# A change to a kernel

A Trainium2 kernel in raw Bass. Each change is traced through the code before it is run; then its result is given, and at the end why.

## The inputs

From the reference program:

~~~python
D_MODEL = 1024
BATCH = 1
SEQ = 256
DEPTH = 1
CTX_LEN = 256
GRID_W = 64
GLA_HEADS = 4
GLA_DK = 128
GLA_DV = 256
GLA_RANK = 16
GLA_TAU = 16.0
GLA_CHUNK = 64
GLA_QK = GLA_HEADS * GLA_DK
GLA_V = GLA_HEADS * GLA_DV
RET_HEADS = 4
RET_DK = 128
RET_DV = 256
RET_CHUNK = 128
RET_QK = RET_HEADS * RET_DK
RET_V = RET_HEADS * RET_DV
ROPE_BASE = 10000.0
N_GROUPS = 4
EXPERTS_PER_GROUP = 8
N_EXPERTS = N_GROUPS * EXPERTS_PER_GROUP
TOP_K = 2
EXPERT_FF = 256
MOE_BLOCK = 128
NORM_EPS = 1e-6
IN_SPLITS = (GLA_QK, GLA_QK, GLA_V, GLA_V, GLA_RANK, GLA_RANK,
             RET_QK, RET_QK, RET_V, RET_V, D_MODEL, D_MODEL)
IN_WIDTH = sum(IN_SPLITS)
HEAD_DIM = 64
ROPE_THETA = 10000.0
EPS = 1e-6
ATTN_SCALE = HEAD_DIM ** -0.5
Q_BLOCK = 128
DSA_HEADS = 8
DSA_Q_RANK = 256
DSA_KV_RANK = 128
IDX_HEADS = 8
IDX_DIM = 64
IDX_SCALE = IDX_HEADS ** -0.5 * IDX_DIM ** -0.5
DSA_TOPK_MAX = 256
NSA_HEADS = 8
NSA_KV_HEADS = 2
NSA_GROUP = NSA_HEADS // NSA_KV_HEADS
CMP_BLOCK = 32
def setup_inputs(seed=0):
    out = dict(first_inputs(seed))
    for name, value in second_inputs(seed + 1).items():
        if name != "x":
            out[name + "_2"] = value
    return out
def setup_inputs(seed=0):
    import zlib
    import numpy as np
    out = dict(_drawn_inputs(seed))
    spreads = {}
    factors = {'b_router_group': 8.0,
     'b_router_expert': 2.759,
     'norm1_g_2': 2.772,
     'dsa_cq_g_2': 3.261,
     'dsa_ckv_g_2': 8.0,
     'idx_k_ln_g_2': 3.867,
     'idx_k_ln_b_2': 4.706,
     'dsa_qn_g_2': 8.0,
     'dsa_kn_g_2': 8.0,
     'nsa_cmp_pe_2': 8.0,
     'nsa_qn_g_2': 8.0,
     'nsa_kn_g_2': 8.0,
     'norm2_g_2': 8.0,
     'mem_norm_g_2': 8.0,
     'xq_norm_g_2': 8.0,
     'xk_norm_g_2': 8.0,
     'norm3_g_2': 9.602}
    for name, (base, spread) in spreads.items():
        noise = np.random.default_rng([zlib.crc32(name.encode()), seed]).standard_normal(out[name].shape)
        drawn = base * np.exp(spread * noise) if base else spread * noise
        out[name] = __import__('jax').numpy.asarray(drawn.astype(out[name].dtype))
    for name, factor in factors.items():
        out[name] = (out[name] * factor).astype(out[name].dtype)
    return out
~~~

## The kernel

This version passes the check below. Parts that the changes do not touch are left out, as marked.

~~~python
import numpy as np
import concourse.bass as bass
from concourse import mybir
from contextlib import ExitStack
F32 = mybir.dt.float32
U32 = mybir.dt.uint32
ALU = mybir.AluOpType
ACT = mybir.ActivationFunctionType
AX = mybir.AxisListType
P = 128
L = 256
NT = L // P
D = 1024
KD = D // P
# ... lines 15 to 17 left out
EPS = 1e-6
GROUPS, PER_GROUP = 4, 8
EXPERTS, FF = 32, 256
PAIRS = EXPERTS // 2
CAP = 64
CT = CAP // NT
QUADS = PAIRS // 2
# ... lines 25 to 36 left out
RING = 6
# ... lines 38 to 115 left out
def plan():
# ... lines 117 to 159 left out
    sums.extend(["rt", "rank"])
    moe_at, moe_sums = len(freed), len(sums)
    for i in range(1, PAIRS, 2):
# ... lines 163 to 190 left out
SUMS, FREED, MOE_AT, MOE_SUMS = plan()
NO = {name: n for n, name in enumerate(SUMS)}
X_AT = NO["xkT1"] + 1
RAW = {"xk": (0, 0, 0), "rt": (4, 2, 2), "pj": (8, 5, 7), "xq": (12, 7, 9), "ff": (16, 11, 13)}
ADA_AT = len(FREED) + MOE_RING
def program(nc, stream, cdram, coldram, rowdram, biasdram, x, ctxt, cvec, wlr_d, wr_d, mem, wukv_d, out):
# ... lines 197 to 200 left out
    with st:
        def sb(name, shape):
            return st.enter_context(nc.sbuf_tensor(name, shape, F32))
        def sem(name):
            return st.enter_context(nc.semaphore(name))
        ring = sb("ring", [P, RING, TW])
# ... lines 207 to 214 left out
        rM = sb("rM", [P, 2])
# ... lines 216 to 218 left out
        ss = sb("ss", [P, 4])
        ms = sb("ms", [P, 4])
        rt = sb("rt", [P, 4])
        rs = sb("rs", [P, 4])
# ... lines 223 to 240 left out
        sp = sb("sp", [P, NT, 4])
# ... lines 242 to 262 left out
        QK, V, ST, FA, LC, LL, CX, SC, GT = 0, 4096, 8192, 12288, 14336, 16384, 18432, 24576, 25600
        xr = region(FA, 4, D)
        junk = region(ST, D)
        junk0 = region(QK + 512, D)
# ... lines 267 to 288 left out
        g1bc, g2bc = region(V, D), region(V + 1024, D)
# ... lines 290 to 292 left out
        hlat = region(ST + 2048, NT, D)
        xn2 = region(QK, NT, D)
# ... lines 295 to 301 left out
        ysb = region(LC + 2560, D)
# ... lines 303 to 312 left out
        memx = region(QK + 2048, NT, D)
# ... lines 314 to 321 left out
        R = region(17920, NT, 36, HD)
# ... lines 323 to 348 left out
        OA = region(0, NT, D)
        oT2 = region(2048, KD, L)
        xn3 = region(4608, NT, D)
        hT3 = region(FA, KD, L)
        qx, qxT = region(22528, NT, 512), region(23552, XH, L)
        xP = [region(24576, 512), region(25088, 512)]
        xPT = [region(25600, 512), region(26112, 512)]
        qsq = region(2048, NT * XH, XD)
        ox = region(0, NT, 512)
        oxT = region(1024, XH, L)
        ffh = region(LC, 32, L)
        bank = [st.enter_context(nc.psum_tensor(f"bank{k}", [P, 512], F32)) for k in range(8)]
        X, Y = bank[4], bank[5]
        O = [bank[6], bank[7]]
        acc = bank[4:8]
        tile_loaded = [sem(f"tile_loaded{k}") for k in range(RING)]
        tables_in, consts_in, x_in, out_done = sem("tables_in"), sem("consts_in"), sem("x_in"), sem("out_done")
        cv_in, cols_in, small_in = sem("cv_in"), sem("cols_in"), sem("small_in")
        rows_in, reload_in, bias_in, nfin_in = sem("rows_in"), sem("reload_in"), sem("bias_in"), sem("nfin_in")
        sum_ready, sum_taken = sem("sum_ready"), sem("sum_taken")
        ada_ready, rows_ready, adaT_ready, mod_ready = sem("ada_ready"), sem("rows_ready"), sem("adaT_ready"), sem("mod_ready")
        ada_in, xv_ready = [sem("ada_low_in"), sem("ada_high_in")], sem("xv_ready")
        x_ready, x_act, x_dve, sc_zero = sem("x_ready"), sem("x_act"), sem("x_dve"), sem("sc_zero")
        own_in = sem("own_in")
        sc_ready = sem("sc_ready")
        squares, means, roots, normed = sem("squares"), sem("means"), sem("roots"), sem("normed")
        lr_ones, rows_zero = sem("lr_ones"), sem("rows_zero")
        la_ready, ctxk_ready = sem("la_ready"), sem("ctxk_ready")
        factors, scores, scores_taken, values, values_taken = (
            sem("factors"), sem("scores"), sem("scores_taken"), sem("values"), sem("values_taken"))
        head_var, head_root, og_ready = sem("head_var"), sem("head_root"), sem("og_ready")
        gbc_ready, mod2_ready, y_done, res_done = sem("gbc_ready"), sem("mod2_ready"), sem("y_done"), sem("res_done")
        rt_sub, rt_exp, rt_dv, rt_ev = sem("rt_sub"), sem("rt_exp"), sem("rt_dv"), sem("rt_ev")
        oh_ready, over_ready, xn_ready, r0_ready = sem("oh_ready"), sem("over_ready"), sem("xn_ready"), sem("r0_ready")
        class Round:
            def __init__(self, tag):
                self.g_done, self.u_done = sem(tag + "gates_done"), sem(tag + "ups_done")
                self.xg_ready, self.xg_taken = sem(tag + "gathered"), sem(tag + "gathered_taken")
                self.t_ready, self.t_taken = sem(tag + "turned"), sem(tag + "turned_taken")
                self.y_ready, self.y_taken = sem(tag + "downs_done"), sem(tag + "downs_taken")
                self.p_ready, self.pw_ready = sem(tag + "places"), sem(tag + "weighted")
                self.sil_ready, self.hid_ready = sem(tag + "silus"), sem(tag + "hidden")
                self.added = sem(tag + "added")
        main, more = Round("moe_"), Round("more_")
        main.ahead, more.ahead = 0, 2
        moved = sem("moved")
        spare_loaded = [sem(f"spare_loaded{k}") for k in range(RING)]
        more_loaded = [sem(f"more_loaded{k}") for k in range(RING)]
        more_spare = [sem(f"more_spare{k}") for k in range(RING)]
# ... lines 398 to 413 left out
        act_step, dve_step = sem("act_step"), sem("dve_step")
        block = st.enter_context(nc.Block())
        @block.sync
        def _(sp):
            def load(t):
                if t >= RING:
                    kind, n = FREED[t - RING]
                    sp.wait_ge({"sum": sum_ready, "xv": xv_ready, "g": main.g_done, "u": main.u_done,
                                "y": main.y_ready, "ffo": ffo_done}[kind], n)
                at = t if t < MOE_AT + MOE_RING else t + MOE_RING
                sp.dma_start(ring[:, t % RING, :], stream[at]).then_inc(tile_loaded[t % RING], 16)
            def load_spare(s):
                sp.dma_start(spare[s], stream[MOE_AT + s]).then_inc(spare_loaded[s], 16)
            sp.dma_start(memx, mem.rearrange("b (i p) d -> p (b i) d", p=P)).then_inc(mem_in, 16)
            def load_ada(h):
                for g in range(4):
                    sp.dma_start(ada1[4 * h + g], stream[ADA_AT + 4 * h + g]).then_inc(ada_in[h], 16)
            branches = MOE_AT - 12
# ... lines 432 to 437 stand in the diff
                if t == branches + 1:
                    sp.wait_ge(sum_ready, NO["m7"] + 1)
                    load_spare(0)
                if t == branches + 5:
                    sp.wait_ge(sum_ready, NO["ot7"] + 1)
                    load_spare(1)
                    sp.wait_ge(values_taken, 8)
                    load_spare(2)
            sp.wait_ge(y_done, 8)
            for s in range(3, RING):
                load_spare(s)
            for s in range(RING):
                kind, n = FREED[MOE_AT + s - RING]
                assert kind == "sum"
                sp.wait_ge(sum_ready, n)
                p = (MOE_AT + s) % RING
                sp.dma_start(ring[:, p, :], stream[MOE_AT + RING + s]).then_inc(tile_loaded[p], 16)
            with sp.Fori(1, QUADS) as q:
                for h in range(2):
                    for s in range(RING):
                        if s < 4:
                            sp.wait_ge((main.g_done, main.u_done)[s // 2], q * 2 + (h - 1))
                        else:
                            sp.wait_ge(main.y_ready, q * 4 + (2 * h - 2))
                        p = (MOE_AT + s) % RING
                        dst, landed = ((spare[s], spare_loaded[s]), (ring[:, p, :], tile_loaded[p]))[h]
                        sp.dma_start(dst, stream[q * (2 * RING) + (MOE_AT + RING * h + s)]).then_inc(landed, 16)
            sp.wait_ge(over_ready, 1)
            over = sp.value_load(over_i[0:1, 0:1], min_val=0, max_val=1)
            with sp.If(over > 0):
                sp.wait_ge(main.y_ready, 2 * PAIRS)
                with sp.Fori(0, L // CAP - 1) as r:
                    with sp.Fori(0, QUADS) as q:
                        for h in range(2):
                            for s in range(RING):
                                if s < 4:
                                    sp.wait_ge((more.g_done, more.u_done)[s // 2], r * PAIRS + (q * 2 + (h + 1)))
                                else:
                                    sp.wait_ge(more.y_ready, r * (2 * PAIRS) + (q * 4 + (2 * h + 2)))
                                p = (MOE_AT + s) % RING
                                dst, landed = ((spare[s], more_spare[s]), (ring[:, p, :], more_loaded[p]))[h]
                                sp.dma_start(dst, stream[q * (2 * RING) + (MOE_AT + RING * h + s)]).then_inc(landed, 16)
                sp.wait_ge(more.y_ready, 2 * PAIRS * (L // CAP - 1) + 4)
            for t in range(MOE_AT + MOE_RING, len(FREED)):
                load(t)
            for i in range(NT):
                sp.wait_ge(x_final, 2 * i + 2)
                sp.dma_start(out[0, P * i:P * i + P, :], hlat[:, i, :]).then_inc(out_done, 16)
            sp.wait_ge(out_done, 16 * NT)
        @block.gpsimd
        def _(pool):
# ... lines 489 to 500 left out
            for i in range(NT):
                pool.wait_ge(squares, 18 + i + 1)
                pool.tensor_scalar(hlat[:, i, :], hlat[:, i, :], rA[:, i:i + 1], None, ALU.mult).then_inc(x2_ready, 1)
            pool.wait_ge(sum_taken, NO["qi1"] + 1)
            turns = Count()
            for i in range(NT):
                src, dst = R[:, i, 16:24, :], R2[:, i, 16:24, :]
                cb = C("cos2")[:, 32 * i:32 * i + 32].unsqueeze(1).broadcast_to([P, H2, 32])
                sb_ = C("sin2")[:, 32 * i:32 * i + 32].unsqueeze(1).broadcast_to([P, H2, 32])
                x1, x2 = src[:, :, 0:32], src[:, :, 32:64]
                for half, (u, v, op) in enumerate(((x1, x2, ALU.subtract), (x2, x1, ALU.add))):
                    pool.tensor_tensor(pt1, u, cb, ALU.mult).then_inc(pool_step, 1)
                    turns.one()
                    pool.tensor_tensor(pt2, v, sb_, ALU.mult).then_inc(pool_step, 1)
                    pool.wait_ge(pool_step, turns.one())
                    pool.tensor_tensor(dst[:, :, 32 * half:32 * half + 32], pt1, pt2, op).then_inc(pool_step, 1)
                    pool.wait_ge(pool_step, turns.one())
            pool.memset(pool_mark[:, :], 0.0).then_inc(idx_q_ready, 1)
        @block.scalar
        def _(act):
            step = Count()
# ... lines 522 to 529 stand in the diff
            taken = Count()
            def take(name):
                assert NO[name] == taken.n, (name, SUMS[taken.n])
                act.wait_ge(sum_ready, NO[name] + 1)
                return bank[NO[name] % NB]
            def copy(name, dst, func=ACT.Copy, scale=1.0, two=256):
                b = take(name)
                act.activation(dst, b[:, :].rearrange("p (a b) -> p a b", b=two), func, scale=scale).then_inc(sum_taken, 1)
                taken.one()
            def turn_scaled(name, dst, k, gain):
                b = take(name)
                for n in range(2):
                    act.activation(dst[:, 2 * k + n, :], b[:, 256 * n:256 * n + 256], ACT.Copy,
                                   scale=col(gain, 2 * k + n)).then_inc((act_step, sum_taken)[n], 1)
                step.one()
                taken.one()
            act.wait_ge(cv_in, 16)
# ... lines 547 to 550 left out
            loads = Count()
            act.wait_ge(tables_in, 16)
            def preload(func):
                n = loads.one() - 1
                act.activation(warm[:, n:n + 1], ones[:, 0:1], func)
            def row_squares(src, n, junk=junk):
                for i in range(n):
                    act.activation(junk, src[:, i, :], ACT.Square, accum_out=ss[:, i:i + 1]).then_inc(squares, 1)
                    act.wait_ge(squares, sq.one())
            preload(ACT.Sqrt)
            act.wait_ge(cols_in, 16)
            for k in (0, 2):
                act.wait_ge(raw_ready, k + 1)
                for n in range(2):
                    ins = act.activation(mT2[:, 2 * k + n, :], bank[4 + k][:, 256 * n:256 * n + 256], ACT.Copy,
                                         scale=col("mem_norm", 2 * k + n))
                ins.then_inc(raw_act, 1)
# ... lines 568 to 577 stand in the diff
                    ins = act.activation(dst[:, i, :], b[:, 256 * i:256 * i + 256], ACT.Copy, scale=r[:, i:i + 1])
                ins.then_inc(sum_taken, 1)
                taken.one()
            for j in range(2):
                copy_rows(f"xk{j}", kx[:, :, TC * j:TC * j + TC], rM)
            act.wait_ge(ada_ready, 1)
            act.activation(ada_rows[:, 0:256], bank[4][:, 0:256], ACT.Copy).then_inc(rows_ready, 1)
# ... lines 585 to 590 stand in the diff
            act.wait_ge(ada_ready, 2)
            act.activation(ada_rows[:, 256:512], bank[5][:, 0:256], ACT.Copy).then_inc(rows_ready, 1)
            act.dma_start(consts[:, 7 * P:], cdram[:, 7 * P:]).then_inc(consts_in, 16)
            act.wait_ge(mod_ready, 2)
            for k in range(0, KD, 2):
                act.wait_ge(x_ready, k + 1)
                for c, h in ((1, hc), (0, hl)):
                    ins = act.activation(h[:, k, :], bank[(X_AT + k) % NB][:, 256 * (1 - c):256 * (1 - c) + 256], ACT.Identity,
                                         bias=mod1[:, 2 * k + c:2 * k + c + 1],
                                         scale=mod1[:, 16 + 2 * k + c:16 + 2 * k + c + 1])
                ins.then_inc(x_act, 1)
            act.wait_ge(xv_ready, 1)
            for i in range(NT):
                ins = act.activation(vx[:, i, TC:2 * TC], bank[7][:, 256 * i:256 * i + 256], ACT.Copy, scale=rM[:, i:i + 1])
            b = take("lr")
            act.activation(lrT[0:64, 0:256], b[0:64, 0:256], ACT.Copy).then_inc(sum_taken, 1)
# ... lines 607 to 649 left out
            def decays(h):
                b = take(f"fac{h}")
                B = b[:, :].rearrange("p (d t) -> p d t", d=2)
# ... lines 653 to 664 left out
                for d in range(2):
# ... lines 666 to 678 left out
                    last = act.activation(f[:, d, 896:1024], B[:, d, near:near + 128], ACT.Exp,
                                          scale=1.0 / TAU, bias=m[:, 1, d, 2:3])
                    if d == 0:
                        last.then_inc(act_step, 1)
                        step.one()
                    else:
                        last.then_inc(sum_taken, 1)
# ... lines 686 to 708 left out
            preload(ACT.Sqrt)
            act.wait_ge(head_var, 1)
            act.activation(hr[:, :], hv[:, :], ACT.Sqrt).then_inc(head_root, 1)
# ... lines 712 to 752 left out
            preload(ACT.Sqrt)
# ... lines 754 to 756 left out
            def piece_squares(src, junk, accum):
                act.activation(junk, src, ACT.Square, accum_out=accum).then_inc(squares, 1)
                act.wait_ge(squares, sq.one())
            def residual_squares(k):
                act.wait_ge(res_done, k + 1)
                for i in range(NT):
                    piece_squares(hlat[:, i, 256 * k:256 * k + 256], region(QK + 1024 + 256 * i, 256), sp[:, i, k:k + 1])
# ... lines 764 to 766 left out
            raw_turned("rt", 0, h2T, mod2[:, 8:9])
            residual_squares(2)
            raw_turned("rt", 1, h2T, mod2[:, 10:11])
            raw_turned("rt", 2, h2T, mod2[:, 12:13])
            residual_squares(3)
            act.wait_ge(means, 3)
            act.activation(rt[:, 0:2], ms[:, 0:2], ACT.Sqrt).then_inc(roots, 1)
# ... lines 774 to 784 left out
            def experts(R, r):
                def gathered(q, fill, n):
                    act.wait_ge(R.xg_ready, n)
                    b = bank[1 + fill % 2]
                    for m in range(2):
                        k = 2 * fill + m
                        ins = act.activation(xgs[q][:, k, :].rearrange("p (e j c) -> p j e c", e=4, j=NT),
                                             b[:, 256 * m:256 * m + 256].rearrange("p (j e c) -> p j e c", e=4, j=NT),
                                             ACT.Identity, bias=mod2[:, k:k + 1], scale=mod2[:, 8 + k:9 + k])
                        if m == 1:
                            ins.then_inc(R.xg_taken, 1)
                fills = 2 * PAIRS + 4
                for f in range(4):
                    gathered(0, f, r * fills + (f + 1))
                with act.Fori(0, QUADS // 2) as i:
                    for n in range(4):
                        q, h = divmod(n, 2)
                        act.wait_ge(R.u_done, r * PAIRS + (i * 4 + (n + 1 + R.ahead)))
                        act.wait_ge(R.hid_ready, r * (PAIRS + 1) + (i * 4 + (n + 1)))
                        act.activation(sil, bank[0][:, 0:FF], ACT.Silu).then_inc(R.sil_ready, 1)
                        gathered(1 - q, 2 * h, r * fills + (i * 8 + (2 * n + 5)))
                        act.wait_ge(R.t_ready, r * PAIRS + (i * 4 + (n + 1)))
                        act.activation(hT_PT, bank[3][:, 0:384], ACT.Copy).then_inc(R.t_taken, 1)
                        gathered(1 - q, 2 * h + 1, r * fills + (i * 8 + (2 * n + 6)))
            preload(ACT.Silu)
            experts(main, 0)
            act.wait_ge(over_ready, 1)
            over = act.value_load(over_i[0:1, 0:1], min_val=0, max_val=1)
            with act.If(over > 0):
                with act.Fori(0, L // CAP - 1) as r:
                    experts(more, r)
                act.wait_ge(more.added, L // CAP)
            preload(ACT.Sqrt)
# ... lines 818 to 824 left out
            act.wait_ge(main.added, 1)
# ... lines 826 to 834 left out
            for n in range(4):
                piece_squares(acc[n][:, :], junk[:, 0:512], sp[:, n // 2, n % 2:n % 2 + 1])
            act.wait_ge(means, 4)
            act.activation(rt[:, 0:2], ms[:, 0:2], ACT.Sqrt).then_inc(roots, 1)
            for i in range(NT):
                act.wait_ge(t_ready, i + 1)
                piece_squares(hlat[:, i, :], junk, ss[:, i:i + 1])
            act.wait_ge(means, 5)
            act.activation(rt[:, 0:2], ms[:, 0:2], ACT.Sqrt).then_inc(roots, 1)
# ... lines 844 to 849 left out
            act.activation(hrt[:, 42:48], hms[:, 42:48], ACT.Sqrt).then_inc(head_rt, 1)
# ... lines 851 to 862 left out
            act.activation(hrt[:, 0:16], hms[:, 0:16], ACT.Sqrt).then_inc(head_rt, 1)
# ... lines 864 to 874 left out
            act.activation(hrt[:, 16:32], hms[:, 16:32], ACT.Sqrt).then_inc(act_step, 1)
            step.one()
            act.activation(hrt[:, 40:42], hms[:, 40:42], ACT.Sqrt).then_inc(head_rt, 1)
# ... lines 878 to 880 left out
            act.activation(hrt[:, 32:40], hms[:, 32:40], ACT.Sqrt).then_inc(head_rt, 1)
            act.wait_ge(sum_taken, taken.n)
            act.activation(gates, p2[:, :, 1736:1760].rearrange("p i (h c) -> p i h c", c=3), ACT.Sigmoid).then_inc(gates_ready, 1)
            preload(ACT.Sqrt)
# ... lines 885 to 892 left out
            act.activation(hrt[0:NCMP, 48:50], hms[0:NCMP, 48:50], ACT.Sqrt).then_inc(head_rt, 1)
# ... lines 894 to 944 left out
            preload(ACT.Sqrt)
# ... lines 946 to 948 left out
            def chunk_squares(k):
                act.wait_ge(sum_taken, NO[f"ao{k}"] + 1)
                for i in range(NT):
                    piece_squares(hlat[:, i, 256 * k:256 * k + 256], tm[1][:, 256 * i:256 * i + 256], sp[:, i, k:k + 1])
# ... lines 953 to 960 left out
            act.wait_ge(means, 6)
            act.activation(rt[:, 0:2], ms[:, 0:2], ACT.Sqrt).then_inc(roots, 1)
# ... lines 963 to 966 left out
            act.activation(hrt[:, 0:8], hms[:, 0:8], ACT.Sqrt).then_inc(head_rt, 1)
# ... lines 968 to 989 left out
            preload(ACT.Sqrt)
# ... lines 991 to 993 left out
            def half_squares(n):
                act.wait_ge(sum_taken, NO[f"xp{n // 2}{n % 2}"] + 1)
                piece_squares(hlat[:, n % 2, 512 * (n // 2):512 * (n // 2) + 512], tm[n % 2], sp[:, n % 2, n // 2:n // 2 + 1])
# ... lines 997 to 1004 left out
            act.wait_ge(means, 7)
            act.activation(rt[:, 0:2], ms[:, 0:2], ACT.Sqrt).then_inc(roots, 1)
# ... lines 1007 to 1010 left out
        def _(pe):
            t = Count()
            done = Count()
            def tile():
                n = t.n
                pe.wait_ge(tile_loaded[n % RING], 16 * (n // RING + 1))
                t.one()
                return ring[:, n % RING, :].rearrange("p (k n) -> p k n", k=KD)
# ... lines 1019 to 1100 left out
            def turn_x(k):
                if k >= NB:
                    pe.wait_ge((x_act, x_dve)[k % 2], (k - NB) // 2 + 1)
                for i in range(4):
                    mm = pe.transpose(bank[(X_AT + k) % NB][:, 128 * i:128 * i + 128], xr[:, i, 128 * k:128 * k + 128], ident)
# ... lines 1106 to 1113 left out
            pe.wait_ge(normed, 4)
# ... lines 1115 to 1137 left out
            pe.wait_ge(own_in, 16)
# ... lines 1139 to 1202 left out
            for i in range(8):
# ... lines 1204 to 1208 left out
                if i < HEADS:
                    F = f.rearrange("p (d s) -> p d s", d=2)
# ... lines 1211 to 1280 left out
            for j in range(4):
                token_rows(f"wo{j}", tile(), yT)
                if j >= 1:
                    pe.wait_ge(res_done, j)
                    if j == 3:
                        raw_turned("rt", 0)
                    turn_raw(j - 1, bank[4 + 2 * ((j - 1) % 2)], bank[5 + 2 * ((j - 1) % 2)])
            b = fresh("rt")
            for c in range(4):
# ... lines 1290 to 1292 left out
                if c < 3:
                    raw_turned("rt", c)
                else:
                    pe.wait_ge(raw_dve, RAW["rt"][2] + 5)
# ... lines 1297 to 1310 left out
            assert t.n == MOE_AT and done.n == MOE_SUMS
            pe.wait_ge(sum_taken, MOE_SUMS - 1)
            def experts(R, r, ring_sem, spare_sem, base):
# ... lines 1314 to 1321 left out
                def scatter():
                    for n in range(2):
                        for j in range(NT):
                            own = slice(2 * CT * j, 2 * CT * j + 2 * CT)
                            mm = pe.matmul(acc[2 * j + n][:, :], hT_PT[own, 256:384], ysb[own, 512 * n:512 * n + 512],
                                           start=False, stop=False, skip_group_check=True)
                    return mm
                fills = 2 * PAIRS + 4
# ... lines 1330 to 1334 left out
                with pe.Fori(0, QUADS // 2) as i:
                    for n in range(4):
                        q, h = divmod(n, 2)
                        def weights(s):
# ... lines 1339 to 1341 left out
                            p = (MOE_AT + s) % RING
# ... lines 1343 to 1345 left out
                        pe.wait_ge(R.hid_ready, r * (PAIRS + 1) + (i * 4 + (n + 1)))
# ... lines 1347 to 1356 left out
                        pe.wait_ge(R.y_taken, r * (2 * PAIRS + 2) + (i * 8 + (2 * n + 2)))
                        gather(2 * h)
                        scatter()
                        pe.wait_ge(R.hid_ready, r * (PAIRS + 1) + (i * 4 + (n + 2)))
                        pe.wait_ge(R.pw_ready, r * QUADS + (i * 2 + (q + 1)))
                        for f in range(2):
                            pe.transpose(bank[3][:, 128 * f:128 * f + 128], hid[:, 128 * f:128 * f + 128], ident)
                        pe.transpose(bank[3][:, 256:384], Pw[:, 128 * h:128 * h + 128], ident).then_inc(R.t_ready, 1)
                        gather(2 * h + 1)
                        pe.wait_ge(R.t_taken, r * PAIRS + (i * 4 + (n + 1)))
                        wd = [weights(4 + e).rearrange("p (k n) -> p k n", k=2) for e in range(2)]
                        for m in range(2):
                            pe.wait_ge(R.xg_taken, r * fills + (i * 8 + (2 * n + 5 + m)))
                            for k in range(2):
                                for j in range(NT):
                                    for e in range(2):
                                        to, of = CT * (2 * j + e), 128 * k + CT * (2 * e + j)
                                        mm = pe.matmul(bank[1 + m][to:to + CT, :], hT_PT[:, of:of + CT],
# ... lines 1375 to 1391 stand in the diff
                    pe.wait_ge(u_dve, k // 2 + 1)
                    pe.wait_ge(u_act, k // 2 + 1)
                b = bank[(NO["pj0"] + k) % NB]
                turn_raw(k, b[:, 0:256], b[:, 256:512])
            w = tile()
            b = fresh("pj0")
            for c in range(4):
                pe.wait_ge((raw_act, raw_dve)[c % 2], RAW["pj"][1 + c % 2] + c // 2 + 1)
                mm = token_chunk(b, w, h1T, c)
            mm.then_inc(sum_ready, 1)
            for j in range(1, 4):
                token_rows(f"pj{j}", tile(), h1T)
            pe.wait_ge(cT_ready, 1)
            for name, tiles in (("cT0", (0, 1)), ("cT1", (2,))):
                b = fresh(name)
                for n, f in enumerate(tiles):
# ... lines 1408 to 1414 left out
            w = ring[:, (t.n - 1) % RING, :].rearrange("p (k n) -> p k n", k=2)
# ... lines 1416 to 1436 left out
            for kv, name in enumerate(("ck", "cv")):
                tile()
                w = ring[:, (t.n - 1) % RING, :].rearrange("p (l e) -> p l e", l=32)
# ... lines 1440 to 1592 left out
            for j in range(2):
                tile()
                w = ring[:, (t.n - 1) % RING, :].rearrange("p (k n) -> p k n", k=4)
# ... lines 1596 to 1615 left out
                feature_rows(f"ff{j}", tile(), hT3)
            for q in range(16):
                tile()
                w = ring[:, (t.n - 1) % RING, :].rearrange("p (k n) -> p k n", k=2)
                pe.wait_ge(ff_ready, q + 1)
                for j in range(NT):
                    for n in range(2):
                        for k in range(2):
                            mm = pe.matmul(acc[2 * j + n][:, :], ffh[:, 2 * q + k, 128 * j:128 * j + 128],
                                           w[:, k, 512 * n:512 * n + 512], start=(q == 0 and k == 0), stop=(q == 15 and k == 1))
                    if q == 15 and j == 0:
                        mm.then_inc(tile0_done, 1)
                mm.then_inc(ffo_done, 1)
            assert done.n == len(SUMS) and t.n == len(FREED)
        @block.vector
        def _(dve):
            step = Count()
            def W(ins):
                ins.then_inc(dve_step, 1)
                dve.wait_ge(dve_step, step.one())
            def root_means(n, when, many, rs=rs):
                dve.wait_ge(squares, when)
                dve.tensor_scalar(ms[:, 0:many], ss[:, 0:many], 1.0 / D, EPS, ALU.mult, ALU.add).then_inc(means, 1)
                dve.wait_ge(roots, n)
                dve.reciprocal(rs[:, 0:many], rt[:, 0:many]).then_inc(dve_step, 1)
                dve.wait_ge(dve_step, step.one())
            dve.wait_ge(cols_in, 16)
            for k in (1, 3):
                dve.wait_ge(raw_ready, k + 1)
                for n in range(2):
                    ins = dve.tensor_scalar(mT2[:, 2 * k + n, :], bank[4 + k][:, 256 * n:256 * n + 256],
# ... lines 1647 to 1656 stand in the diff
            W(dve.tensor_reduce(hms[:, 0:8], ksq, AX.X, ALU.add))
            dve.tensor_scalar(hms[:, 0:8], hms[:, 0:8], 1.0 / XD, EPS, ALU.mult, ALU.add).then_inc(head_ms, 1)
# ... lines 1659 to 1664 stand in the diff
                dve.wait_ge(adaT_ready, b2 + 1)
                turned1 = bank[(6, 4)[b2]][:, 0:256].rearrange("p (n g r) -> p g n r", n=2, g=4)
                ins = dve.tensor_tensor(m1[:, 8 * b2:8 * b2 + 8, :].rearrange("p (g n) c -> p g n c", n=2),
                                        turned1[:, :, :, 0:2],
                                        bias1[:, 8 * b2:8 * b2 + 8, :].rearrange("p (g n) c -> p g n c", n=2),
                                        ALU.add)
                if b2 == 0:
                    ins.then_inc(mod_ready, 1)
            W(ins)
            dve.scalar_tensor_tensor(m1[:, 8:16, :], m1[:, 8:16, :], 1.0,
                                     cols_of("norm_mix").unsqueeze(2).broadcast_to([P, 8, 2]),
                                     ALU.add, ALU.mult).then_inc(mod_ready, 1)
            dve.wait_ge(mod_ready, 2)
            for k in range(1, KD, 2):
                dve.wait_ge(x_ready, k + 1)
                for c, h in ((1, hc), (0, hl)):
# ... lines 1681 to 1705 left out
            def gla_factors(h):
                dve.wait_ge(sum_taken, NO[f"fac{h}"] + 1)
                F = fac[h % 2].rearrange("p (d s) -> p d s", d=2)
# ... lines 1709 to 1713 left out
                for d in range(2):
# ... lines 1715 to 1717 left out
                    last = dve.tensor_tensor(F[:, d, 896:1024], F[:, d, 896:1024], gk[:, h, near:near + 128], ALU.mult)
                    if d == 0:
                        last.then_inc(dve_step, 1)
                        step.one()
                    else:
                        last.then_inc(factors, 1)
# ... lines 1724 to 1742 left out
            for i in range(8):
# ... lines 1744 to 1763 left out
                for j in range(NT):
# ... lines 1765 to 1769 left out
                    if i < HEADS:
                        last = dve.tensor_tensor(og[j][:, i, :], o, gate[i % 2][:, j, :], ALU.mult)
                    else:
                        last = dve.scalar_tensor_tensor(og[j][:, i, :], o, mvv[:, i, j, 0:1], gate[i % 2][:, j, :],
                                                        ALU.subtract, ALU.mult)
                    if j == 0:
                        last.then_inc(dve_step, 1)
                        step.one()
                    else:
                        last.then_inc(values_taken, 1)
# ... lines 1780 to 1787 left out
            dve.tensor_scalar(hv[:, :], hv[:, :], EPS, None, ALU.add).then_inc(head_var, 1)
            dve.wait_ge(head_root, 1)
            dve.reciprocal(hv[:, :], hr[:, :]).then_inc(dve_step, 1)
# ... lines 1791 to 1823 left out
            dve.memset(hT_PT, 0.0).then_inc(main.y_taken, 1)
            dve.memset(ysb, 0.0).then_inc(main.y_taken, 1)
            W(dve.memset(hid, 0.0))
            dve.memset(sil, 0.0).then_inc(main.hid_ready, 1)
# ... lines 1828 to 1831 left out
            def pieces_root(n, when, many, r, r_ready=None):
                dve.wait_ge(squares, when)
                W(dve.tensor_reduce(ss[:, 0:2], sp[:, :, 0:many], AX.X, ALU.add))
                dve.tensor_scalar(ms[:, 0:2], ss[:, 0:2], 1.0 / D, EPS, ALU.mult, ALU.add).then_inc(means, 1)
                dve.wait_ge(roots, n)
                ins = dve.reciprocal(r, rt[:, 0:2])
# ... lines 1838 to 1842 left out
            for j in range(4):
# ... lines 1844 to 1851 left out
                if j >= 1:
                    raw_turned("rt", j - 1, h2T, mod2[:, 8 + 2 * j - 1:8 + 2 * j])
            dve.wait_ge(raw_ready, RAW["rt"][0] + 4)
# ... lines 1855 to 1863 left out
            dve.wait_ge(sum_ready, NO["rt"] + 1)
            for j in range(NT):
                ins = dve.scalar_tensor_tensor(lg[:, j, :], bank[NO["rt"] % NB][:, 64 * j:64 * j + 36], r0[:, j:j + 1],
                                               rowc[:, :], ALU.mult, ALU.add)
            ins.then_inc(sum_taken, 1)
            dve.wait_ge(sum_taken, NO["rt"] + 1)
# ... lines 1870 to 1912 left out
            S(dve.reciprocal(r2[9], r2[8]))
# ... lines 1914 to 1929 left out
            def experts(R, r, first):
                def per_expert(v, j, e):
                    return v[:, j, bass.ds(e, 4)].unsqueeze(2).broadcast_to([P, 4, CT])
                def of_tile(j):
                    return Pm[:, j, :].rearrange("p (e c) -> p e c", e=4)
                def places(e, n):
                    for j in range(NT):
                        ins = dve.tensor_tensor(of_tile(j), per_expert(pos, j, e), slots, ALU.is_equal)
                        if j == 1:
                            ins.then_inc(R.p_ready, 1)
                            dve.wait_ge(R.p_ready, n)
                if not first:
                    dve.wait_ge(R.added, r + 1)
                    dve.tensor_scalar(pos, pos, -float(CT), None, ALU.add).then_inc(moved, 1)
                    dve.wait_ge(moved, r + 1)
                    dve.memset(hT_PT, 0.0).then_inc(R.y_taken, 1)
                    dve.memset(ysb, 0.0).then_inc(R.y_taken, 1)
                places(0, r * (QUADS + 1) + 1)
                if first:
                    overflow()
                else:
                    dve.memset(sil, 0.0).then_inc(R.hid_ready, 1)
                with dve.Fori(0, QUADS // 2) as i:
                    for n in range(4):
                        q, h = divmod(n, 2)
                        if h == 0:
                            for j in range(NT):
                                ins = dve.tensor_tensor(
                                    Pw.rearrange("p (h j x) -> p j h x", h=2, j=NT)[:, j, :, :].rearrange("p h (e c) -> p h e c", e=2),
                                    of_tile(j).rearrange("p (h e) c -> p h e c", h=2),
                                    per_expert(cw, j, i * 8 + 4 * q).rearrange("p (h e) c -> p h e c", h=2), ALU.mult)
                            ins.then_inc(R.pw_ready, 1)
                            dve.wait_ge(R.pw_ready, r * QUADS + (i * 2 + (q + 1)))
                            dve.wait_ge(R.xg_taken, r * (2 * PAIRS + 4) + (i * 8 + (4 * q + 4)))
                            places(i * 8 + (4 * q + 4), r * (QUADS + 1) + (i * 2 + (q + 2)))
                        dve.wait_ge(R.u_done, r * PAIRS + (i * 4 + (n + 1 + R.ahead)))
                        dve.wait_ge(R.sil_ready, r * PAIRS + (i * 4 + (n + 1)))
                        dve.tensor_tensor(hid, sil, bank[0][:, FF:2 * FF], ALU.mult).then_inc(R.hid_ready, 1)
                        for m in range(2):
                            dve.wait_ge(R.y_ready, r * (2 * PAIRS) + (i * 8 + (2 * n + m + 1 + 2 * R.ahead)))
                            dve.tensor_tensor(ysb[:, 512 * m:512 * m + 512], bank[1 + m][:, :],
                                              g2bc[:, 512 * m:512 * m + 512], ALU.mult).then_inc(R.y_taken, 1)
            experts(main, 0, True)
            over = dve.value_load(over_i[0:1, 0:1], min_val=0, max_val=1)
            with dve.If(over > 0):
                dve.wait_ge(main.added, 1)
                dve.memset(sil, 0.0).then_inc(more.added, 1)
                with dve.Fori(0, L // CAP - 1) as r:
                    experts(more, r, False)
                dve.wait_ge(more.added, L // CAP)
            dve.wait_ge(main.added, 1)
# ... lines 1981 to 1992 left out
            dve.wait_ge(squares, 18)
            W(dve.tensor_reduce(ss[:, 2:4], sp[:, :, 0:2], AX.X, ALU.add))
            dve.tensor_scalar(ms[:, 0:2], ss[:, 2:4], 1.0 / D, EPS, ALU.mult, ALU.add).then_inc(means, 1)
            dve.wait_ge(roots, 4)
            dve.reciprocal(rA[:, :], rt[:, 0:2]).then_inc(rA_ready, 1)
            dve.wait_ge(rA_ready, 1)
            W(dve.tensor_tensor(ms[:, 2:4], rA[:, :], rA[:, :], ALU.mult))
            dve.wait_ge(squares, 20)
            W(dve.tensor_tensor(ms[:, 2:4], ms[:, 2:4], ss[:, 0:2], ALU.mult))
            dve.tensor_scalar(ms[:, 0:2], ms[:, 2:4], 1.0 / D, EPS, ALU.mult, ALU.add).then_inc(means, 1)
            dve.wait_ge(roots, 5)
            W(dve.reciprocal(r1[:, :], rt[:, 0:2]))
# ... lines 2005 to 2021 left out
            S(dve.tensor_scalar(hms[:, 42:44], mvv[:, 0, :, 1], EPS, None, ALU.add))
            step.one()
            S(dve.tensor_scalar(m4[:, :, 0:1], m4[:, :, 0:1], 1.0 / 256, EPS, ALU.mult, ALU.add))
            step.one()
            dve.wait_ge(dve_step, step.n)
            dve.tensor_scalar(m4[:, :, 1:2], m4[:, :, 1:2], 1.0 / 128, EPS, ALU.mult, ALU.add).then_inc(head_ms, 1)
            dve.wait_ge(head_rt, 2)
            W(dve.reciprocal(hms[:, 42:48], hrt[:, 42:48]))
# ... lines 2030 to 2087 left out
            dve.tensor_scalar(hms[:, 0:16], hms[:, 0:16], 1.0 / HD, EPS, ALU.mult, ALU.add).then_inc(head_ms, 1)
            rotate_heads(34, 36, doubled=True)
            dve.wait_ge(head_rt, 3)
            W(dve.reciprocal(hms[:, 0:16], hrt[:, 0:16]))
# ... lines 2092 to 2094 left out
            dve.memset(ss[:, 3:4], 0.0).then_inc(heads_ready, 1)
# ... lines 2096 to 2099 left out
            W(dve.tensor_scalar(hms[:, 16:32], hms[:, 16:32], 1.0 / HD, EPS, ALU.mult, ALU.add))
            dve.tensor_scalar(hms[:, 40:42], hms[:, 40:42], 1.0 / HD, EPS, ALU.mult, ALU.add).then_inc(head_ms, 1)
            dve.wait_ge(head_rt, 4)
            S(dve.reciprocal(hms[:, 40:42], hrt[:, 40:42]))
            step.one()
            W(dve.reciprocal(hms[:, 16:32], hrt[:, 16:32]))
# ... lines 2106 to 2108 left out
            dve.memset(ss[:, 3:4], 0.0).then_inc(heads_ready, 1)
# ... lines 2110 to 2118 left out
            dve.tensor_scalar(hms[:, 32:40], hms[:, 32:40], 1.0 / HD, EPS, ALU.mult, ALU.add).then_inc(head_ms, 1)
# ... lines 2120 to 2128 left out
            W(dve.reciprocal(hms[:, 32:40], hrt[:, 32:40]))
            head_norm(26, 34, 2, 32, [(26, 30, "kn_slc"), (30, 34, "kn_win")])
            rotate_heads(26, 34, doubled=True)
            dve.memset(ss[:, 3:4], 0.0).then_inc(heads_ready, 1)
# ... lines 2133 to 2135 left out
            dve.tensor_scalar(hms[0:NCMP, 48:50], hms[0:NCMP, 48:50], 1.0 / HD, EPS, ALU.mult, ALU.add).then_inc(head_ms, 1)
            dve.wait_ge(head_rt, 6)
            W(dve.reciprocal(hms[0:NCMP, 48:50], hrt[0:NCMP, 48:50]))
# ... lines 2139 to 2142 left out
            dve.memset(ss[:, 3:4], 0.0).then_inc(kc_ready, 1)
# ... lines 2144 to 2175 left out
            W(dve.reciprocal(crs, crs))
# ... lines 2177 to 2186 left out
            dve.memset(ss[:, 3:4], 0.0).then_inc(o_taken, 1)
            def finish(g):
# ... lines 2189 to 2191 left out
                W(dve.reciprocal(r, r))
# ... lines 2193 to 2254 left out
            dve.tensor_scalar(hms[:, 0:8], hms[:, 0:8], 1.0 / XD, EPS, ALU.mult, ALU.add).then_inc(head_ms, 1)
            dve.wait_ge(head_rt, 7)
            W(dve.reciprocal(hms[:, 0:8], hrt[:, 0:8]))
# ... lines 2258 to 2265 left out
            W(dve.reciprocal(ssum[:, 0:8], ssum[:, 0:8]))
# ... lines 2267 to 2301 left out
def stream_of(a):
# ... lines 2303 to 2322 left out
    for i in range(PAIRS):
        for name, cut in (("w_expert_gate", column_tile), ("w_expert_up", column_tile), ("w_expert_down", row_tile)):
            s += [cut(a[name][0, 2 * i + e], 0) for e in range(2)]
    win2 = np.zeros((D, 1792), np.float32)
# ... lines 2327 to 2368 left out
def kernel(**inputs):
# ... lines 2370 to 2376 left out
    out = nc.dram_tensor("out", (1, L, D), F32, kind="ExternalOutput").ap()
# ... lines 2378 to 2380 left out
~~~

## The check

Each version is built for the chip and then run in the instruction-level simulator with its race detector on. The run must end, and the outputs must be finite and agree with the reference within bounds. A version can fail by a data race, a semaphore race, a deadlock, NaN or inf, wrong values, a read of memory that it has not written, or a refusal by the build. The simulator fills memory that was never written with NaN and refuses most reads of bytes that still belong to an earlier tile.

## Change 1, to the kernel above

~~~diff
--- before.py
+++ after.py
@@ -432,6 +432,8 @@
             for t in range(MOE_AT):
                 if t == 2:
                     load_ada(0)
+                    sp.dma_start(xr[:, 2:4, :], x.rearrange("b (i p) d -> p (b i) d", p=P)).then_inc(x_in, 16)
+                    sp.dma_start(xr[:, 0:2, :], ctxt.rearrange("b (i p) d -> p (b i) d", p=P)).then_inc(x_in, 16)
                 elif t == 3:
                     load_ada(1)
                 load(t)
@@ -522,8 +524,6 @@
             act.dma_start(consts[:, 0:7 * P], cdram[:, 0:7 * P]).then_inc(tables_in, 16)
             act.dma_start(cv[:, :], cvec).then_inc(cv_in, 16)
             act.dma_start(cols[:, :], coldram).then_inc(cols_in, 16)
-            act.dma_start(xr[:, 2:4, :], x.rearrange("b (i p) d -> p (b i) d", p=P)).then_inc(x_in, 16)
-            act.dma_start(xr[:, 0:2, :], ctxt.rearrange("b (i p) d -> p (b i) d", p=P)).then_inc(x_in, 16)
             act.dma_start(wlr[0:65, :], wlr_d[:, 0:1024]).then_inc(small_in, 16)
             act.dma_start(wr[:, :], wr_d).then_inc(small_in, 16)
             act.dma_start(wukv[:, :], wukv_d).then_inc(small_in, 16)
@@ -568,10 +568,6 @@
             row_squares(memx, 2, junk0)
             act.wait_ge(means, 1)
             act.activation(rt[:, 0:2], ms[:, 0:2], ACT.Sqrt).then_inc(roots, 1)
-            act.wait_ge(x_in, 32)
-            row_squares(xr, 4, junk0)
-            act.wait_ge(means, 2)
-            act.activation(rt[:, 0:4], ms[:, 0:4], ACT.Sqrt).then_inc(roots, 1)
             def copy_rows(name, dst, r):
                 b = take(name)
                 for i in range(NT):
@@ -585,6 +581,10 @@
             act.dma_start(wlr_own[0:65, :], wlr_d[:, 1024:2048]).then_inc(own_in, 16)
             act.wait_ge(head_ms, 1)
             act.activation(hrt[:, 0:8], hms[:, 0:8], ACT.Sqrt).then_inc(head_rt, 1)
+            act.wait_ge(x_in, 32)
+            row_squares(xr, 4, junk0)
+            act.wait_ge(means, 2)
+            act.activation(rt[:, 0:4], ms[:, 0:4], ACT.Sqrt).then_inc(roots, 1)
             copy_rows("xv0", vx[:, :, 0:TC], rM)
             for k in range(2):
                 copy(f"xkT{k}", kxT[:, 2 * k:2 * k + 2, :], scale=col("xk_g", 0))
@@ -1375,17 +1375,20 @@
                                                        wd[e][:, k, 512 * m:512 * m + 512], start=(k == 0), stop=(k == 1),
                                                        skip_group_check=True)
                             mm.then_inc(R.y_ready, 1)
-                pe.wait_ge(R.y_taken, r * (2 * PAIRS + 2) + (2 * PAIRS + 2))
-                scatter().then_inc(R.added, 1)
+                def last():
+                    pe.wait_ge(R.y_taken, r * (2 * PAIRS + 2) + (2 * PAIRS + 2))
+                    scatter().then_inc(R.added, 1)
+                return last
             pe.wait_ge(xn_ready, 2)
-            experts(main, 0, tile_loaded, spare_loaded, lambda s: 16 * ((MOE_AT + s) // RING + 1))
+            main_last = experts(main, 0, tile_loaded, spare_loaded, lambda s: 16 * ((MOE_AT + s) // RING + 1))
             pe.wait_ge(over_ready, 1)
             over = pe.value_load(over_i[0:1, 0:1], min_val=0, max_val=1)
+            main_last()
             with pe.If(over > 0):
                 for s_ in (more.g_done, more.u_done, more.y_ready, more.y_ready) * 2:
                     pe.matmul(bank[3][0:1, 0:2], ident[:, 0:1], ident[:, 0:2], start=True, stop=True).then_inc(s_, 1)
                 with pe.Fori(0, L // CAP - 1) as r:
-                    experts(more, r, more_loaded, more_spare, lambda s: 16)
+                    experts(more, r, more_loaded, more_spare, lambda s: 16)()
             t.n += MOE_RING
             for k in range(4):
                 if k % 2 == 0:
@@ -1647,10 +1650,6 @@
                                             col("mem_norm", 2 * k + n), None, ALU.mult)
                 ins.then_inc(raw_dve, 1)
             root_means(1, 2, 2, rM)
-            dve.wait_ge(x_in, 32)
-            root_means(2, 6, 4, rs)
-            for i in range(4):
-                dve.tensor_scalar(xr[:, i, :], xr[:, i, :], rs[:, i:i + 1], None, ALU.mult).then_inc(normed, 1)
             dve.wait_ge(sum_taken, NO["xk1"] + 1)
             k8 = kx.rearrange("p i (h e) -> p (i h) e", h=XH)
             W(dve.tensor_tensor(ksq, k8, k8, ALU.mult))
@@ -1659,6 +1658,10 @@
             dve.wait_ge(head_rt, 1)
             W(dve.reciprocal(hms[:, 0:8], hrt[:, 0:8]))
             dve.tensor_tensor(k8, k8, hms[:, 0:8].unsqueeze(2).broadcast_to([P, 8, XD]), ALU.mult).then_inc(kx_ready, 1)
+            dve.wait_ge(x_in, 32)
+            root_means(2, 6, 4, rs)
+            for i in range(4):
+                dve.tensor_scalar(xr[:, i, :], xr[:, i, :], rs[:, i:i + 1], None, ALU.mult).then_inc(normed, 1)
             m1 = mod1[:, :].rearrange("p (k c) -> p k c", c=2)
             bias1 = cols[:, 0:16].unsqueeze(2).broadcast_to([P, 16, 2])
             for b2 in range(2):
~~~

### Trace

1. The diff, in its order:
 - Sync queue: two DMAs into `xr[:, 2:4, :]` and `xr[:, 0:2, :]`, each adding 16 to `x_in`, now stand at `t == 2`, after `load_ada(0)`.
 - Scalar queue: the same two DMAs are gone.
 - Scalar: `act.wait_ge(x_in, 32)`, `row_squares(xr, 4, junk0)`, the wait for `means` 2 and the second root are removed before `copy_rows`.
 - Scalar: the same lines return after the `hrt[:, 0:8]` root and before `copy_rows("xv0", ...)`.
 - Tensor: the last scatter of `experts` becomes the returned closure `last`. The main round calls it after the `over_ready` wait and the `value_load`; the extra round calls it at once.
 - Vector: the wait for `x_in`, `root_means(2, 6, 4, rs)` and the four scalings of `xr` move from before the key norm to after `kx_ready`.

2. Can the sync queue stall before it issues the x loads? `load(0)` and `load(1)` come first. The wait inside `load` is under `if t >= RING`, with RING = 6, so neither waits. `load_ada(0)` has four DMAs and no wait. The first possible stall is t = 6. The x loads are issued unconditionally, and `xr` is written under the same name. Memory: `xr` is floats 12288 to 16383 of the region. These DMAs previously had no wait either, so the move takes away no ordering that protected an earlier user of these bytes.

3. Can 32 on `x_in` be met before both loads land? The two loads add 16 + 16 and nothing printed adds more. The Trainium skill's DMA page says that the full increment means all data has landed, while intermediate counts do not. Both readers wait for 32, the sum of both, so the order in which the two finish does not matter. No intermediate value is waited on.

4. Counts on `squares`. Memory rows give 1 and 2, and `root_means(1, 2, 2, rM)` waits for 2. The four rows of `xr` then give 3, 4, 5, 6, and `root_means(2, 6, 4, rs)` waits for 6. Between old and new place no printed line increments `squares`; `copy_rows` and the `ada_rows` copy do not. The `sq` counter therefore yields the same values. `means` goes 1, 2 and `roots` 1, 2 in the same engine order.

5. Are `ss`, `ms` and `rt` overwritten too soon? Scalar rewrites `ss[:, 0:1]` after its earlier `act.wait_ge(means, 1)`, which follows the Vector read of `ss`. Vector rewrites `ms` after having waited for `roots` 1, which follows the Scalar read. Scalar rewrites `rt` after `means` 2, which Vector produces only after `dve.wait_ge(dve_step, step.one())` closed the reciprocal of `rt` into `rM`. All three are ordered.

6. Does the new order make a cycle between Scalar and Vector? Vector: `rM`, wait for sum_taken of xk1, square, reduce, head_ms 1, wait for head_rt 1, kx_ready, wait for x_in 32 and squares 6, means 2, wait for roots 2, normed 1 to 4. Scalar: roots 1, xk0 and xk1 copies, wait for ada_ready 1, rows_ready 1, wait for head_ms 1, head_rt 1, squares 3 to 6, wait for means 2, roots 2, xv0. Head_ms comes before head_rt on Vector, head_rt before the squares on Scalar, and means 2 needs only squares 6. This pair closes.

7. Does Tensor enter that chain? It must produce xk0, xk1 and ada_ready 1 without `normed`. Its `pe.wait_ge(normed, 4)` stands after the definition of `turn_x`, and the lines around it are left out. The printed constants give support: `X_AT = NO["xkT1"] + 1` puts the x turns after the xk, xv0 and xkT sums, and `turn_x(k)` is the reader of `xr`. The sync queue fetches the first ada half after stream tiles 0 and 1, matching an ada product early after xk. `kx_ready`, needed for the key turns, now comes earlier relative to `normed`. Scalar's xv0 copy waits for means 2, which does not need Tensor beyond ada_ready 1. No printed line shows a cycle; the exact place of ada_ready 1 against the normed wait is unseen.

8. Who else owns `junk0`, floats 512 to 1535, at the later time? Buffers written before the first use of `junk0` and still live, such as `mT2`, would already collide in `row_squares(memx, 2, junk0)`. `memx` is 2048 to 4095, disjoint. `ksq` may lie anywhere: its reduce is waited through `W` before head_ms 1, and Scalar waits for head_ms 1 before the squares. Two open names are `kx` and `ada_rows`, now written before these squares; their regions are left out. `ada_rows` has a width of 512, which would fit below float 512, but that is no proof. Nothing printed places either in 512 to 1535.

9. Are the normalised rows still ready for their readers? The four scalings of `xr` still give `normed` 1 to 4, after the Scalar squares have finished, because `root_means` waited for squares 6. Tensor waits for 4 before the turns. The Vector adaT and mod work follows the scalings and needs adaT_ready, whose Scalar source for half one, rows_ready 1, precedes the moved block. Half two needs Scalar's later copies, which need roots 2 through Scalar's own order.

10. The expert tail. Vector calls `overflow()` right after `places(0, 1)` and before its loop; other engines wait for `over_ready`, so the flag is not dependent on `main.added`. Tensor's wait before `main_last()` therefore does not wait on itself. The closure keeps R = main and r = 0: y_taken must reach 2 * 16 + 2 = 34, which is two memsets plus 8 * 4 = 32 products. Loop trips i = 0, 3, 7 give y_taken 6, 18, 34 at their ends. The last scatter then adds added 1.

11. Does the read before the scatter disturb anything? `over_i` is only read and the register is used by the If after. The scatter writes banks 4 to 7 and reads `hT_PT` and `ysb`; Vector starts the extra round behind `dve.wait_ge(main.added, 1)`, so its memsets cannot pass. In the extra round the trailing `()` runs inside the Fori, so y_taken target r * 34 + 34 and `more.added` each round are kept. `t.n += MOE_RING` is unchanged.

12. Weighing: every counter traced agrees, and both handshakes close. The riskiest new access is the late write of `junk0` after `kx` exists; for `ksq` it is closed by `act.wait_ge(head_ms, 1)`, while the regions of `kx` and `ada_rows` are not printed. The second residual risk is the unseen Tensor order around `normed`. Neither gives a fault on the printed lines, so the forecast is that the version passes.

Verdict before the run: it passes the check (chance of passing: 80 in 100).

### Result

The version failed with a data race.

~~~text
RaceCondition: Single-core race (core 0)
READ(rM) without proper synchronization with prior op WRITE(rM) which is DVE instruction #6, but this READ is only synchronized with DVE instructions through #5.
Prior Instruction I-5927 : DVE Reciprocal wait:S[roots]>=1 out=[dt.float32@rM_set:[[2, 128], [1, 2]]] in=[dt.float32@rt_set:[[4, 128], [1, 2]]]  update:S[dve_step]++1
Current Instruction I-647 : ACT Activation wait:S[sum_ready]>=1 out=[dt.float32@arena_set+4096:[[26624, 128], [1, 256]]] in=[dt.float32@bank0_set:[[512, 128], [1, 256]], 0, dt.float32@rM_set:[[2, 128], [1, 1]], 0] func=ActivationFunctionType.Copy 
~~~

## Trying a fix

The message says that Scalar's Copy into the arena, `copy_rows("xk0", ..., rM)`, reads `rM` while ordered only after Vector instruction 5; the write is instruction 6. The printed Vector lines give that count: four `tensor_scalar` into `mT2`, then the `ms` product that raises `means` to 1, then the reciprocal into `rM`. Scalar's wait for `means` 1 therefore covers only instruction 5. Before the change Scalar waited for `means` 2 ahead of `copy_rows`, and Vector raised that only after waiting on the reciprocal's `dve_step`. Moving that wait below the xk copies set off the race. The repair must order the xk copies after the reciprocal, without waiting for x. Its increment is the first on `dve_step`, so Scalar can wait for 1 there. The later readers of `rM`, xv0 and `vx`, still follow `means` 2.

~~~diff
--- before.py
+++ after.py
@@ -575,4 +575,5 @@
                 ins.then_inc(sum_taken, 1)
                 taken.one()
+            act.wait_ge(dve_step, 1)
             for j in range(2):
                 copy_rows(f"xk{j}", kx[:, :, TC * j:TC * j + TC], rM)
~~~

The reciprocal needs only `roots` 1, which Scalar raises before the new wait, so no cycle arises. Vector itself waits for `dve_step` 1 before any later increment, so those follow the counted one and the new wait is no semaphore race. No count changes. What remains is a hidden second fault: for instance the regions of `ada_rows` and `kx` against the later `junk0` writes, or the left-out Tensor order around `normed`. These are unproven, so some doubt stays. Chance of passing: 84 in 100.

The patched version passed the check.

The run confirms that ordering the xk copies after the reciprocal into `rM` suffices, with no further fault under this check; the patched version was not run on a chip. The patch cures the race and keeps every move of the change. It adds no wait for x. It relies on the reciprocal staying the first increment of `dve_step`: a Vector step inserted before it would let the wait for 1 pass early.

## Why change 1 failed

The deciding rule is in the Trainium skill's architecture overview: engines run in parallel, are ordered only by semaphores, and unsynchronised access to the same memory is a real hazard. Before the change the wait for the second `means` value protected the copies, although it stood there for the statistics of `xr`. A chip could therefore scale with an unfinished `rM`; this was not run.

The trace in hindsight. Step 5 checked the shared statistics and concluded "All three are ordered", which holds for its three, `ss`, `ms` and `rt`. The fourth, `rM`, appears there only as the destination of the reciprocal, and its read by Scalar was never tested. Step 6 lists "`rM`" on Vector and "xk0 and xk1 copies" on Scalar as a chain free of cycles, without asking which wait orders the second after the first. Freedom from a cycle does not show that a read follows its write.

Step 10 also miscounts. `QUADS // 2` is 4, so the trips are i = 0 to 3, with no i = 7. `main.y_taken` ends them at 10, 18, 26 and 34; the values 6 and 18 given for i = 0 and 3 are wrong, though the final 34 is right.

To carry over. When a wait moves down past other instructions, list every buffer that those instructions read or write and that another engine, or off TensorE an earlier instruction of the same engine, also accesses, and on TensorE every PSUM bank and quadrant that matmuls from different row tiles of one tiling mode write. Where at least one of the two accesses is a write, or where two engines access one PSUM bank and quadrant, reads included, check that a remaining wait or an explicit drain orders the pair: a read after the write it needs has completed, a write after the earlier reads and writes of the same bytes, and in one PSUM bank and quadrant one engine's access after the other's, or one such row tile's write after the other's. A semaphore value raised after the writer's own step wait may have been guarding a buffer it is not named for.
